# A change to a kernel

A Trainium2 kernel in raw Bass. Each change is traced through the code before it is run; then its result is given, and at the end why.

## The inputs

From the reference program:

~~~python
D_MODEL = 1024
BATCH = 1
SEQ = 512
DEPTH = 1
GRID_W = 64
CTX_LEN = 256
MIX_W = D_MODEL
NA_HEADS = 8
NA_HEAD_DIM = 64
NA_W = NA_HEADS * NA_HEAD_DIM
NA_KH = 8
NA_KW = 16
SGU_GROUPS = 8
SGU_W = MIX_W - NA_W
SGU_GROUP_DIM = SGU_W // SGU_GROUPS
SGU_CHUNK = 128
IN_COLS = 3 * NA_W + 2 * SGU_W
N_GROUPS = 4
EXPERTS_PER_GROUP = 4
N_EXPERTS = N_GROUPS * EXPERTS_PER_GROUP
TOP_K = 2
D_EXPERT = D_MODEL // 2
N_MOD = 6
EPS = 1e-6
DEPTH_2 = 2
D_MIX = D_MODEL
D_CONV = D_MIX // 4
D_LRU = D_MIX // 4
D_ATTN = D_MIX // 2
CONV_KERNEL = 31
LRU_HEADS = 4
LRU_HEAD_DIM = D_LRU // LRU_HEADS
LRU_CONV = 4
LRU_C = 8.0
HEAD_DIM = 64
N_Q_HEADS = D_ATTN // HEAD_DIM
N_KV_HEADS = 2
GQA_REP = N_Q_HEADS // N_KV_HEADS
KV_DIM = N_KV_HEADS * HEAD_DIM
WINDOW = 128
BLOCK = 128
REL_BUCKETS = 32
REL_MAX_DIST = 128
D_FF = 2816
ALPHA = (2.0 * DEPTH_2) ** 0.25
BETA = (8.0 * DEPTH_2) ** -0.25
LN_EPS = 1e-5
D_IN = 2 * D_CONV + 2 * D_LRU + D_ATTN + 2 * KV_DIM
def setup_inputs(seed=0):
    out = dict(first_inputs(seed))
    for name, value in second_inputs(seed + 1).items():
        if name != "x":
            out[name + "_2"] = value
    return out
def setup_inputs(seed=0):
    import zlib
    import numpy as np
    out = dict(_drawn_inputs(seed))
    spreads = {}
    factors = {'q_gain': 8.0,
     'k_gain': 8.0,
     'rpb': 8.0,
     'sgu_ln': 200.0,
     'sgu_b': 200.0,
     'out_gain': 16.587,
     'rg_b': 200.0,
     're_b': 200.0,
     'conv_dw_b_2': 8.0,
     'conv_ln_g_2': 3.138,
     'conv_ln_b_2': 8.0,
     'lru_conv_b_2': 3.857,
     'lru_ba_2': 64.0,
     'lru_bx_2': 31.638,
     'attn_sinks_2': 23.436,
     'rg_w': 2.889,
     're_w': 3.533,
     'w1': 2.746,
     'rel_bias_2': 2.782}
    for name, (base, spread) in spreads.items():
        noise = np.random.default_rng([zlib.crc32(name.encode()), seed]).standard_normal(out[name].shape)
        drawn = base * np.exp(spread * noise) if base else spread * noise
        out[name] = __import__('jax').numpy.asarray(drawn.astype(out[name].dtype))
    for name, factor in factors.items():
        out[name] = (out[name] * factor).astype(out[name].dtype)
    return out
~~~

## The kernel

This version passes the check below. Parts that the changes do not touch are left out, as marked.

~~~python
import concourse.bass as bass
from concourse import mybir
from contextlib import ExitStack
import numpy as np
import math
f32 = mybir.dt.float32
f32r = mybir.dt.float32r
ALU = mybir.AluOpType
ACT = mybir.ActivationFunctionType
AX = mybir.AxisListType
ds = bass.ds
P = 128
SEQ = 512
D = 1024
KC = D // P
TB = SEQ // P
HALF = 512
LAYERS = 2
D_FF = 2816
FC = D_FF // P
# ... lines 21 to 34 left out
NEG = -1e30
# ... lines 36 to 38 left out
CTX = 256
CB_ = CTX // P
EPS = 1e-6
NCOL = 5
NB_ROWS = 8
GRID = 64
KW = 16
RP = 2 * GRID - 1
NDR = 15
WCOLS = 32
QCOLS = 16
WIN = NB_ROWS * WCOLS
W_FROM = [0, 8, 24, 32]
W_KIND = [0, 1, 1, 2]
GROUPS, EPG, EXPERTS = 4, 4, 16
# ... lines 54 to 59 left out
    def __init__(self, at, pairs=0):
        self.at, self.pairs, self.slot = at, pairs, at % 2
# ... lines 62 to 67 left out
        self.nc, self.A, self.PS = nc, A, PS
        self.rows = nc.dram_tensor("dist_rows", [QH, P, DIST], f32, kind="Internal").ap()
        self.bucket_hot, self.relb = room[0:32, 0, 0:DIST], room[0:32, 0, DIST:DIST + QH]
        self.mask, self.by_dist = room[:, 0, HALF:HALF + DIST], room[:, 1, 0:DIST]
        self.wide = room[0:32, 1, HALF:HALF + P]
        self.loaded, self.widened, self.product, self.ready, self.stored = [sem("dist_" + n) for n in ("loaded", "widened", "product", "ready", "stored")]
# ... lines 74 to 94 left out
def shared(nc, ctx):
    S = Shared()
    sb = lambda n, shape, dt=f32: ctx.enter_context(nc.sbuf_tensor(n, shape, dt))
    sem = lambda n: ctx.enter_context(nc.semaphore(n))
    S.xtok = sb("xtok", [P, TB, D])
    S.xT_hi = sb("xT_hi", [P, KC, SEQ], f32r)
    S.xT_lo = sb("xT_lo", [P, KC, SEQ], f32r)
    S.raw = sb("w_raw", [P, 4, D])
    S.whi = sb("w_part_hi", [P, 2, D], f32r)
    S.wlo = sb("w_part_lo", [P, 2, D], f32r)
    S.ident = sb("identity", [P, P])
    S.PS = ctx.enter_context(nc.psum_tensor("PS", [P, 8, 512], f32))
    S.w_loaded = [sem("w_loaded0"), sem("w_loaded1")]
    S.w_hi, S.w_lo, S.w_used = sem("w_hi_ready"), sem("w_lo_ready"), sem("w_used")
    return S
def first_block(nc, ctx0, S, A, stop=None):
    xtok, xT_hi, xT_lo, raw, whi, wlo, ident, PS = S.xtok, S.xT_hi, S.xT_lo, S.raw, S.whi, S.wlo, S.ident, S.PS
# ... lines 112 to 114 left out
    def sem(n):
        own_sems.append(nc.alloc_semaphore(n))
        return own_sems[-1]
# ... lines 118 to 136 left out
    XT = (xT_hi, xT_lo)
# ... lines 138 to 140 left out
    ssum = sb(ctx, "sum_of_squares", [P, 8])
    tmp = sb(ctx, "evac_tmp1", [P, 2, SEQ])
    out_gT = sb(ctx, "out_gainT", [P, KC])
    v_rows = nc.dram_tensor("v_rows", [SEQ, HALF], f32, kind="Internal").ap()
# ... lines 145 to 163 left out
    late_rows = nc.dram_tensor("late_rows", [4, D], f32, kind="Internal").ap()
# ... lines 165 to 176 left out
        def _(sp):
            sp.dma_start(c2[:, :, :], A["cT"]).then_inc(s_c, 16)
            for i, (q0, q1) in enumerate(ADA_LOADS):
                if i == 1:
                    sp.dma_start(xtok[:, :, :], A["x"][0].rearrange("(b p) d -> p b d", p=P)).then_inc(s_x, 16)
                sec, k0 = q0 // KC, q0 % KC
                sp.dma_start(wada[:, q0:q1, :], A["w_ada"][0, k0 * P:(k0 + q1 - q0) * P, sec * D:(sec + 1) * D].rearrange("(k p) n -> p k n", p=P)).then_inc(s_aw[i], 16)
            for n in range(2):
                w_in_tile(sp, n)
            sp.dma_start(xn[:, TB:, :], A["ctx"][0].rearrange("(b p) d -> p b d", p=P)).then_inc(s_ctx, 16)
        @block.gpsimd
        def _(pool):
            nc.gpsimd.memset(sc4[:, :, 2:4], 0.0)
            nc.gpsimd.memset(eps6[:, :], EPS)
            pool.drain().then_inc(s_rps, 1)
# ... lines 192 to 301 left out
    HC = (hc_hi, hc_lo)
    def chunk(i):
        kc, of_ctx = i % KC, i // KC
        src = PS[:, 4 + kc // 2, kc % 2 * CTX:(kc % 2 + 1) * CTX] if of_ctx else PS[:, kc, :]
# ... lines 306 to 308 left out
        src, b, s, (hi, _), full = chunk(i)
# ... lines 310 to 315 left out
        nc.scalar.activation(hi, src, ACT.Identity, bias=b, scale=s).then_inc(hi1, 1)
    def modulate_dve(dve, i):
        src, b, s, (hi, lo), full = chunk(i)
# ... lines 319 to 371 left out
        def _(pool):
            nc.gpsimd.memset(ones_p[:, :], 1.0)
            pool.drain().then_inc(s_rps, 1)
            pool.wait_ge(tr1, 2 * KC - len(EARLY))
            pool.wait_ge(evac1, 2)
            pool.dma_start(nbt[:, :, :], A["rpb_windows"]).then_inc(s_tab, 16)
            pool.wait_ge(s_tab, 16)
            pool.wait_ge(evac1, 5)
            pool.dma_start(v_rows.rearrange("(b p) d -> p b d", p=P), v_tok[:, 0:TB, :]).then_inc(s_vst, 16)
            pool.drain()
            for h in range(8):
                nc.gpsimd.memset(q_own[own[1 - h % 2], h, :].bitcast(f32), 0.0)
            for c in range(4):
                pool.wait_ge(ev_a, c + 1)
                for p in range(2):
                    nc.gpsimd.tensor_copy(q_own[own[p], 2 * c + p, :], q_parts[own[p], 2 * c + p, :])
            pool.wait_ge(s_vst, 16)
# ... lines 389 to 583 left out
    S.distance_rows = DistanceRows(nc, raw, sem, A, PS)
# ... lines 585 to 622 left out
        def _(sp):
            S.distance_rows.loads(sp)
            for b in range(2):
                value_rows(sp, b)
            sp.dma_start(ga_row[:, :], late_rows[3, :].partition_broadcast(P)).then_inc(s_lst, 16)
            S.distance_rows.stores(sp)
            for n in range(2):
                w_out_tile(sp, n)
            sp.wait_ge(s_z, 1)
            sp.dma_start(ys[MIN_BLOCKS * P:, :].rearrange("(j p) d -> p j d", p=P),
                         vs[:, 0:2, :].rearrange("p a n -> p (a n)").unsqueeze(1).to_broadcast([P, MAX_BLOCKS - MIN_BLOCKS, D])).then_inc(s_zd, 16)
            sp.wait_ge(s_zd, 16)
            sp.wait_ge(s_lst, 80)
# ... lines 636 to 804 left out
    with nc.Block() as block:
        @block.gpsimd
        def _(pool):
            nc.gpsimd.memset(sqb[:, 0:2, :], 0.0).then_inc(s_z2, 1)
            pool.wait_ge(s_z2, 1)
            pool.dma_start(xs_rows.rearrange("(j p) d -> p j d", p=P),
                           sqb[:, 0:2, :].rearrange("p a n -> p (a n)").unsqueeze(1).to_broadcast([P, MAX_BLOCKS + 1, D])).then_inc(s_xsz, 16)
            pool.wait_ge(s_xsz, 16)
        @block.sync
        def _(sp):
            for n in range(2, 8):
                w_out_tile(sp, n)
            for k, row in enumerate((1, 0)):
                sp.wait_ge(w_lo, N_WIN + 7 + k)
                sp.dma_start(raw[:, k, :], late_rows[row, :].partition_broadcast(P)).then_inc(s_late_in, 16)
            sp.wait_ge(s_late_in, 32)
# ... lines 821 to 894 left out
        def _(pe):
            def transposes(i):
                kc = MERGE_ORDER[i]
                src = ug if kc >= 4 else ona
# ... lines 899 to 932 left out
    hf = sb(moe, "h_ffn", [P, TB, D])
    slots = sb(moe, "slots", [P, 2, TB])
    slot_i = sb(moe, "slot_index", [P, 2, TB], mybir.dt.int32)
    gates = sb(moe, "gates", [P, 2, TB])
    gf_row = sb(moe, "gf_row", [P, D])
    plan = sb(moe, "plan", [P, 32], mybir.dt.int32)
    RAW, PART, FIRST, NT = 12, 6, 8, 12
    raw_more = sb(moe, "expert_w_raw", [P, RAW - 4, D])
    e_ld = [sem(f"ex_loaded{k}") for k in range(RAW)]
    def e_raw(s):
        s %= RAW
        if 4 <= s < 8:
            return raw[:, (s - 2) % 4, :]
        return raw_more[:, s if s < 4 else s - 4, :]
    def load_up(sp, s, e, n):
        src = A["w1" if n < 4 else "w3"][0, e, n % 4 * 2 * P:(n % 4 + 1) * 2 * P, :].rearrange("a (p k) n -> p (a k) n", p=P)
        sp.dma_start(e_raw(s).rearrange("p (a n) -> p a n", n=D_EXP), src).then_inc(e_ld[s % RAW], 16)
    def load_down(sp, s, e, k):
        src = A["w2"][0, e, k * P:(k + 1) * P, :].rearrange("a (k p) n -> p (a k) n", p=P)
        sp.dma_start(e_raw(s).rearrange("p (a n) -> p a n", n=D), src).then_inc(e_ld[s % RAW], 16)
    xs_tok = sb(moe, "slot_tokens", [P, D])
    flat_hi, flat_lo = (t[:, :, :].rearrange("p k n -> p (k n)").rearrange("p (s n) -> p s n", n=D) for t in (xT_hi, xT_lo))
    def part(flat, more, s):
        s %= PART
        return more[:, s, :] if s < 2 else flat[:, s - 2, :]
    e_whi = lambda s: part(flat_hi, whi, s)
    e_wlo = lambda s: part(flat_lo, wlo, s)
    e_hi, e_lo, e_used, e_sc, e_xs, e_xt, e_xh, e_xl, e_sl, e_hd, e_tr, e_hh, e_hl, e_y, e_st, e_all = [
        sem("ex_" + n) for n in ("hi", "lo", "used", "rows_scattered", "rows_loaded", "rows_tr", "rows_hi", "rows_lo", "silu", "hid", "tr",
                                 "hT_hi", "hT_lo", "y", "store", "all_stored")]
    e_half, e_half_hi, e_half_lo = [sem("ex_first_half_" + n) for n in ("tr", "hi", "lo")]
    class At:
        def __init__(self, j, n, back=0, turns=None):
            self.first = isinstance(j, int) and j == back
            self.n = n
            self.slot = n if self.first else FIRST + n
            turns = turns if turns is not None else 0 if self.first else j - (1 + back)
            done = n + 1 if self.first else FIRST + n + 1
            self.done = turns * NT + done
            self.free = turns * NT + (done - PART)
            self.loads = turns * 16 + 16 * (self.slot // RAW + 1)
    def tail(engine):
        near, last = [engine.value_load(plan[0:1, at:at + 1], min_val=EXPERTS - 2, max_val=MAX_BLOCKS) for at in (26, 25)]
# ... lines 976 to 978 left out
    def expert_lo(t):
        nc.vector.wait_ge(e_hi, t.done)
        nc.vector.tensor_tensor(e_wlo(t.slot), e_raw(t.slot), e_whi(t.slot).bitcast(f32), ALU.subtract).then_inc(e_lo, 1)
    def scatter(i):
        k, b = i // TB, i % TB
        nc.gpsimd.indirect_dma_start(out=xs_rows[:, :], out_offset=bass.IndirectOffsetOnAxis(ap=slot_i[:, k, b:b + 1], axis=0), in_=hf[:, b, :], in_offset=None).then_inc(e_sc, 16)
    rt = ExitStack()
    shf_row, scf_row = raw[:, 1, :], raw[:, 0, :]
    gf_loaded = sem("gf_row_loaded")
    hfT = sb(rt, "hfT", [P, KC, SEQ])
    hf_hi, hf_lo = sb(rt, "h_ffn_hi", [P, TB, D], f32r), sb(rt, "h_ffn_lo", [P, TB, D], f32r)
    in_first = sb(rt, "first_slots_hot", [P, TB, P], f32r)
    rw = sb(rt, "router_w", [P, KC, 20])
    rbT = sb(rt, "router_b", [20, 1])
    lower = sb(rt, "before", [P, P])
    ones = sb(rt, "ones_rt", [P, P])
    first4 = sb(rt, "first4", [P, 4])
    jrow = sb(rt, "block_numbers", [P, P])
    lgT = sb(rt, "logitsT", [20, SEQ])
    SETS = TB * (1 + GROUPS)
    r80 = sb(rt, "r80", [P, 6, SETS, 4])
    top = sb(rt, "set_tops", [P, 4, SETS])
    r1 = sb(rt, "r1", [P, 4, TB])
    r16 = sb(rt, "r16", [P, 8, TB, 16])
    unit16 = sb(rt, "ones_row", [P, 16])
    cnt = sb(rt, "counts", [P, 6, 16])
    jk = sb(rt, "slot_constants", [P, 2, 16])
    over = sb(rt, "over", [P, 16, 3])
# ... lines 1007 to 1214 stand in the diff
    sb(ex, "line_pad_rows", [P, 48])
    yb = sb(ex, "y_buf", [P, D])
    xs_hi = sb(ex, "rows_T_hi", [P, KC, P], f32r)
    xs_lo = sb(ex, "rows_T_lo", [P, KC, P], f32r)
    sl = sb(ex, "silu_e", [P, D_EXP])
    hid = sb(ex, "hidden_e", [P, D_EXP])
    hT_hi = sb(ex, "hidden_T_hi", [P, KE, P], f32r)
# ... lines 1222 to 1232 stand in the diff
        sp.wait_ge(e_sc, 16 * 2 * TB)
        rows(1)
        for k in range(4):
            wait_lo(sp, At(0, k + 4))
            load_down(sp, FIRST + 8 + k, slice(0, 1), k)
        with sp.Fori(2, n_blocks) as j:
            e = sp.value_load(plan[0:1, ds(j, 1)], min_val=0, max_val=EXPERTS - 1)
            for n in range(8):
                wait_lo(sp, At(j, n, 1))
# ... lines 1242 to 1246 left out
            for k in range(4):
                wait_lo(sp, At(j, 8 + k, 1))
                load_down(sp, FIRST + 8 + k, ds(e, 1), k)
        sp.wait_ge(e_xt, n_blocks)
        rows(n_blocks)
        e = sp.value_load(plan[0:1, ds(n_blocks - 1, 1)], min_val=0, max_val=EXPERTS - 1)
        for k in range(4):
            wait_lo(sp, Near(k))
            load_down(sp, FIRST + k, ds(e, 1), k)
        for k in range(4):
# ... lines 1257 to 1272 stand in the diff
            n = t.n
            wait_lo(pe, t)
            for kk in range(2):
                kc = n % 4 * 2 + kk
                last = product(PS[:, 2 + n // 4, :], XS, (slice(None), kc), (e_whi(t.slot), e_wlo(t.slot)), (slice(None), slice(kk * D_EXP, (kk + 1) * D_EXP)), kc == 0, kc == KC - 1)
            last.then_inc(e_used, 1)
        def down(t, k):
            wait_lo(pe, t)
            for h in range(2):
                last = product(PS[:, 6 + h, :], HT, (slice(None), k), (e_whi(t.slot), e_wlo(t.slot)), (slice(None), slice(h * HALF, (h + 1) * HALF)), k == 0, k == KE - 1)
            last.then_inc(e_used, 1)
        def hidden_T(n):
            for k in range(KE):
# ... lines 1286 to 1291 stand in the diff
            if n in (0, 2):
                pe.wait_ge(*((e_half_lo, 1) if n == 0 else (e_xl, 1)))
            up(At(0, n))
            if n == 5:
                rows_T(2, True)
        with pe.Fori(1, n_blocks) as j:
# ... lines 1298 to 1307 left out
            for k in range(KE):
                down(At(j, 8 + k), k)
        pe.wait_ge(e_hd, n_blocks + 1)
        hidden_T(n_blocks)
        pe.wait_ge(e_hl, n_blocks)
        pe.wait_ge(e_y, n_blocks)
# ... lines 1314 to 1319 stand in the diff
        def hi(t):
            act.wait_ge(e_ld[t.slot % RAW], t.loads)
            if not (t.first and t.n < PART):
                act.wait_ge(e_used, t.free)
            nc.scalar.activation(e_whi(t.slot), e_raw(t.slot), ACT.Copy).then_inc(e_hi, 1)
        def rows_hi(n):
            act.wait_ge(e_xt, n)
            nc.scalar.activation(xs_hi[:, :, :].rearrange("p k n -> p (k n)"), PS[:, 0:2, :].rearrange("p a n -> p (a n)"), ACT.Copy).then_inc(e_xh, 1)
        def hidden_hi(n):
            act.wait_ge(e_tr, n)
            nc.scalar.activation(hT_hi[:, :, :].rearrange("p k n -> p (k n)"), PS[:, 4, :], ACT.Copy).then_inc(e_hh, 1)
        def silu(n, t):
            act.wait_ge(e_used, t.done)
            act.wait_ge(e_hd, n)
            nc.scalar.activation(sl[:, :], PS[:, 2, :], ACT.Silu).then_inc(e_sl, 1)
# ... lines 1335 to 1340 stand in the diff
            hi(At(0, n))
        def turn(j, first):
            hi(At(j, 0))
            hi(At(j, 1))
            if first:
                silu(1, At(0, 3))
                for n in range(2, 5):
                    hi(At(j, n))
            act.wait_ge(e_used, At(j, 7, 1).done)
# ... lines 1350 to 1368 left out
        first_tiles()
        send(n_blocks)
# ... lines 1371 to 1376 stand in the diff
            dve.wait_ge(e_xh, n)
            V.tensor_tensor(xs_lo[:, :, :].rearrange("p k n -> p (k n)"), PS[:, 0:2, :].rearrange("p a n -> p (a n)"), xs_hi[:, :, :].rearrange("p k n -> p (k n)").bitcast(f32), ALU.subtract).then_inc(e_xl, 1)
# ... lines 1379 to 1382 left out
        def hidden_lo(n):
            dve.wait_ge(e_hh, n)
            V.tensor_tensor(hT_lo[:, :, :].rearrange("p k n -> p (k n)"), PS[:, 4, :], hT_hi[:, :, :].rearrange("p k n -> p (k n)").bitcast(f32), ALU.subtract).then_inc(e_hl, 1)
        def rows_out(n, done):
            dve.wait_ge(e_used, done)
            dve.wait_ge(e_st, 16 * n)
            V.tensor_tensor(yb[:, :], PS[:, 6:8, :].rearrange("p a n -> p (a n)"), gf_row[:, :], ALU.mult).then_inc(e_y, 1)
# ... lines 1390 to 1392 left out
        for h in range(2):
            dve.wait_ge(*((e_half_hi, 1) if h == 0 else (e_xh, 1)))
# ... lines 1395 to 1400 stand in the diff
            for n in range(5 if first else 2):
                lo(At(j, n))
            hidden(j, At(j, 7, 1))
            rows_lo(j + 1)
            for n in range(5 if first else 2, 7):
                lo(At(j, n))
# ... lines 1407 to 1424 left out
    S.ys, S.slot_i, S.gates = ys, slot_i, gates
    S.experts_sp, S.experts_pool, S.experts_pe, S.experts_act, S.experts_dve = experts_sp, experts_pool, experts_pe, experts_act, experts_dve
# ... lines 1427 to 1431 left out
    S.finish_first = finish
# ... lines 1433 to 1439 left out
CUT = SEQ // 2
# ... lines 1441 to 1445 left out
        self.loads = 16 * (n // 4 + 1) + 16 * turns
        self.used, self.first = used + 4 * turns, first
        self.free = free + 4 * turns if free else None
def second_block(nc, ctx, S, A, out):
    xtok, xT_hi, xT_lo, ident, PS = S.xtok, S.xT_hi, S.xT_lo, S.ident, S.PS
    whi, wlo = S.whi, S.wlo
    def sem(n):
        return ctx.enter_context(nc.semaphore(n))
# ... lines 1454 to 1475 left out
    XT = (xT_hi, xT_lo)
# ... lines 1477 to 1479 left out
    FIRST = [0, 66, 88, 154, 220, 242]
# ... lines 1481 to 1488 left out
    def ffn_tile(s, k, h=None, tail=None, turns=0):
# ... lines 1490 to 1492 left out
        if k < 2 * UP_HEAD:
            at = FC - 12 + 2 * (k - 2)
# ... lines 1495 to 1553 left out
    def sums(b, h):
        at = xtok[:, b, h * HALF:(h + 1) * HALF]
# ... lines 1556 to 1571 left out
    def ln_finish_dve(dve, s, half, rows_done=None):
        at = slice(2 * half, 2 * half + 2)
# ... lines 1574 to 1592 left out
        for kc in (0, 4, 1, 5, 2, 6, 3, 7):
# ... lines 1594 to 1596 left out
    def turn_act(act, s, half, kc):
        src, cols = turned(half, kc)
# ... lines 1599 to 1604 left out
        src, cols = turned(half, kc)
# ... lines 1606 to 1651 left out
                def _(pool):
                    if s == 0:
                        S.experts_pool(pool)
                        for b in range(TB):
                            for k in range(2):
                                nc.gpsimd.indirect_dma_start(out=y_rows[2 * b + k], out_offset=None, in_=S.ys[:, :], in_offset=bass.IndirectOffsetOnAxis(ap=S.slot_i[:, k, b:b + 1], axis=0)).then_inc(y_in[b], 16)
                        nc.gpsimd.memset(eps[:, :], LN_EPS)
                        nc.gpsimd.memset(ones_ch[:, :], 1.0 / 256.0)
                        pool.drain().then_inc(consts_set, 1)
# ... lines 1661 to 1922 left out
                def _(sp):
                    sp.dma_start(small[:, :, 0:42], A["mix_small_2"][l]).then_inc(m["small_loaded"], 16)
                    sp.dma_start(sink_l[:, :], A["attn_sinks_2"][l, :].partition_broadcast(P)).then_inc(m["small_loaded"], 16)
                    for n in (4, 5):
                        load_tile(sp, T(n), mix_src(l, n))
                    sp.dma_start(bias_tab[:, :, :], S.distance_rows.table()).then_inc(m["table_in"], 16)
                    sp.wait_ge(m["pads_set"], l + 1)
                    for ch in range(2):
                        for hh in range(2):
                            for dst, src in ((gate_a, "lru_wa_2"), (gate_x, "lru_wx_2")):
                                sp.dma_start(dst[hh * HD:(hh + 1) * HD, ch, hh * HD:(hh + 1) * HD], A[src][l, 2 * ch + hh]).then_inc(m["gates_loaded"], 16)
                    for n in range(6, N_MIN):
                        load_tile(sp, T(n), mix_src(l, n))
                    norm_rows(sp, s)
                @block.gpsimd
                def _(pool):
                    nc.gpsimd.memset(glu[:, :, 0:CONV_K - 1], 0.0)
                    nc.gpsimd.memset(gate_a[:, :, :], 0.0)
                    nc.gpsimd.memset(gate_x[:, :, :], 0.0)
                    nc.gpsimd.memset(xb[:, :, 0:LRU_K - 1], 0.0)
                    pool.drain()
                    for p in range(2):
                        nc.gpsimd.memset(k_lo[own[1 - p], p, :].bitcast(f32), 0.0)
                    pool.drain().then_inc(m["pads_set"], 1)
# ... lines 1947 to 2166 left out
                def _(sp):
                    for n in range(4):
                        load_tile(sp, Unplaced(TO(0).n + n), mout_src(l, n))
                @block.gpsimd
                def _(pool):
                    nc.gpsimd.tensor_tensor(xc[:, :, :], xc[:, :, :], i_g[:, :, :], ALU.mult).then_inc(m["gated_in"], 1)
# ... lines 2173 to 2319 left out
                def _(sp):
                    for n in range(4, N_MOUT):
                        load_tile(sp, TO(n), mout_src(l, n))
                    ahead.load(sp)
# ... lines 2324 to 2416 left out
    at = np.arange(3 * P)
# ... lines 2418 to 2436 left out
    A = {n: g(n) for n in (
        "x", "ctx", "w_ada", "b_ada", "w_in", "sgu_ln", "w_out", "rg_b", "re_b", "w1", "w3", "w2", "ffn_w_gate_2", "ffn_w_up_2",
        "ffn_w_down_2", "ln_g_2", "ln_b_2", "lru_wa_2", "lru_wx_2", "w_out_2")}
# ... lines 2440 to 2445 left out
    qr, qc, kr, kc = np.ogrid[0:NB_ROWS, 0:QCOLS, 0:NB_ROWS, 0:WCOLS]
# ... lines 2447 to 2449 left out
        at = np.where((col >= start) & (col < start + KW), GRID - 1 + col - QCOLS * b - qc, RP)
# ... lines 2451 to 2466 left out
def build(nc, A, out):
    with ExitStack() as ctx:
        S = shared(nc, ctx)
# ... lines 2470 to 2475 left out
    arrays, A = {}, {}
    for name, a in laid_out(inputs).items():
        arrays["in_" + name] = a
        A[name] = nc.dram_tensor("in_" + name, a.shape, mybir.dt.from_np(a.dtype), kind="ExternalInput").ap()
# ... lines 2480 to 2482 left out
~~~

## The check

Each version is built for the chip and then run in the instruction-level simulator with its race detector on. The run must end, and the outputs must be finite and agree with the reference within bounds. A version can fail by a data race, a semaphore race, a deadlock, NaN or inf, wrong values, a read of memory that it has not written, or a refusal by the build. The simulator fills memory that was never written with NaN and refuses most reads of bytes that still belong to an earlier tile.

## Change 1, to the kernel above

~~~diff
--- before.py
+++ after.py
@@ -1007,208 +1007,202 @@
     jmore = sb(rt, "block_constants", [P, 2, 24])
     bj = sb(rt, "by_block", [P, 24, 16])
     bjf = sb(rt, "by_block_sum", [P, 32])
-    q_ld, q_n, q_tr, q_ev, q_ev_v, q_lgT, q_lgT_out, q_lg, q_e1, q_e2, q_m, q_rk, q_x, q_hh, q_slots, q_in, q_xs = [sem("rt_" + n) for n in (
-        "loaded", "norm", "tr", "evac", "evac_v", "logitsT", "logitsT_out", "logits", "exp_in", "exp_out", "mask", "rank", "ones_set", "rows_hi", "slots", "first_hot", "first_rows")]
-    with nc.Block() as block:
-        @block.sync
-        def _(sp):
-            for d, n in ((rw[:, :, :], "router_w"), (lower[:, :], "before"), (first4[:, :], "first4"), (jrow[:, :], "jrow")):
-                sp.dma_start(d, A[n]).then_inc(q_ld, 16)
-            sp.dma_start(rbT[0:4, :], A["rg_b"][0].unsqueeze(1)).then_inc(q_ld, 16)
-            sp.dma_start(rbT[4:20, :], A["re_b"][0].rearrange("g e -> (g e)").unsqueeze(1)).then_inc(q_ld, 16)
-            for n in range(FIRST - 2):
-                load_up(sp, n, slice(0, 1), n)
-            for n in range(RAW - FIRST):
-                load_up(sp, FIRST + n, slice(1, 2), n)
-            sp.wait_ge(q_n, TB)
-            for n in range(FIRST - 2, FIRST):
-                load_up(sp, n, slice(0, 1), n)
-            sp.dma_start(gf_row[:, :], late_rows[2, :].partition_broadcast(P)).then_inc(gf_loaded, 16)
-        @block.gpsimd
-        def _(pool):
-            nc.gpsimd.memset(ones[:, :], 1.0)
-            nc.gpsimd.memset(unit16[:, :], 1.0)
-            nc.gpsimd.memset(r16[:, 4, 0, :], 0.0)
-            pool.drain().then_inc(q_x, 1)
-            pool.wait_ge(q_slots, 1)
-            for i in range(5):
-                scatter(i)
-        @block.scalar
-        def _(act):
-            def expert_hi(n):
-                t = At(0, n)
-                act.wait_ge(e_ld[t.slot % RAW], t.loads)
-                nc.scalar.activation(e_whi(t.slot), e_raw(t.slot), ACT.Copy).then_inc(e_hi, 1)
-            for kc in range(0, KC, 2):
-                act.wait_ge(q_tr, kc + 1)
-                nc.scalar.activation(hfT[:, kc, :], PS[:, kc, :], ACT.Copy).then_inc(q_ev, 1)
+    q_ld, q_n, q_tr, q_ev, q_ev_v, q_lgT, q_lgT_out, q_lg, q_e1, q_e2, q_m, q_rk, q_x, q_hh, q_slots, q_in, q_xs, q_plan = [sem("rt_" + n) for n in (
+        "loaded", "norm", "tr", "evac", "evac_v", "logitsT", "logitsT_out", "logits", "exp_in", "exp_out", "mask", "rank", "ones_set", "rows_hi", "slots", "first_hot", "first_rows", "plan_set")]
+    def router_sp(sp):
+        for d, n in ((rw[:, :, :], "router_w"), (lower[:, :], "before"), (first4[:, :], "first4"), (jrow[:, :], "jrow")):
+            sp.dma_start(d, A[n]).then_inc(q_ld, 16)
+        sp.dma_start(rbT[0:4, :], A["rg_b"][0].unsqueeze(1)).then_inc(q_ld, 16)
+        sp.dma_start(rbT[4:20, :], A["re_b"][0].rearrange("g e -> (g e)").unsqueeze(1)).then_inc(q_ld, 16)
+        for n in range(FIRST - 2):
+            load_up(sp, n, slice(0, 1), n)
+        for n in range(RAW - FIRST):
+            load_up(sp, FIRST + n, slice(1, 2), n)
+        sp.wait_ge(q_n, TB)
+        for n in range(FIRST - 2, FIRST):
+            load_up(sp, n, slice(0, 1), n)
+        sp.dma_start(gf_row[:, :], late_rows[2, :].partition_broadcast(P)).then_inc(gf_loaded, 16)
+    def router_pool(pool):
+        nc.gpsimd.memset(ones[:, :], 1.0)
+        nc.gpsimd.memset(unit16[:, :], 1.0)
+        nc.gpsimd.memset(r16[:, 4, 0, :], 0.0)
+        pool.drain().then_inc(q_x, 1)
+        pool.wait_ge(q_slots, 1)
+        for i in range(5):
+            scatter(i)
+    def router_act(act):
+        def expert_hi(n):
+            t = At(0, n)
+            act.wait_ge(e_ld[t.slot % RAW], t.loads)
+            nc.scalar.activation(e_whi(t.slot), e_raw(t.slot), ACT.Copy).then_inc(e_hi, 1)
+        for kc in range(0, KC, 2):
+            act.wait_ge(q_tr, kc + 1)
+            nc.scalar.activation(hfT[:, kc, :], PS[:, kc, :], ACT.Copy).then_inc(q_ev, 1)
+        for b in range(TB):
+            act.wait_ge(q_n, b + 1)
+            nc.scalar.activation(hf_hi[:, b, :], hf[:, b, :], ACT.Copy).then_inc(q_hh, 1)
+        act.wait_ge(q_lgT, 1)
+        nc.scalar.activation(lgT[:, :], PS[0:20, 0, :], ACT.Identity, bias=rbT[:, 0:1]).then_inc(q_lgT_out, 1)
+        for n in range(3):
+            expert_hi(n)
+        act.wait_ge(q_e1, 2)
+        nc.scalar.activation(r1[:, 2, :], r1[:, 1, :], ACT.Exp).then_inc(q_e2, 1)
+        nc.scalar.activation(r80[:, 5, 0:TB, :], r80[:, 4, 0:TB, :], ACT.Exp).then_inc(q_e2, 1)
+        for n in range(3, PART):
+            expert_hi(n)
+        for h in range(2):
+            act.wait_ge(q_in, h + 1)
+            nc.scalar.activation(xs_tok[:, h * HALF:(h + 1) * HALF], PS[:, 6 + h, :], ACT.Copy).then_inc(q_xs, 1)
+    def router_pe(pe):
+        for b in range(TB):
+            pe.wait_ge(q_n, b + 1)
+            for kc in range(KC):
+                last = nc.tensor.transpose(PS[:, kc, b * P:(b + 1) * P], hf[:, b, kc * P:(kc + 1) * P], ident[:, :])
+                if b == TB - 1:
+                    last.then_inc(q_tr, 1)
+        pe.wait_ge(q_ld, 96)
+        for kc in range(KC):
+            pe.wait_ge(q_ev_v if kc % 2 else q_ev, kc // 2 + 1)
+            last = nc.tensor.matmul(PS[0:20, 0, :], rw[:, kc, :], hfT[:, kc, :], start=kc == 0, stop=kc == KC - 1)
+        last.then_inc(q_lgT, 1)
+        pe.wait_ge(q_lgT_out, 1)
+        for b in range(TB):
+            last = nc.tensor.transpose(PS[:, 1, b * 20:(b + 1) * 20], lgT[:, b * P:(b + 1) * P], ident[0:20, 0:20])
+        last.then_inc(q_lg, 1)
+        pe.wait_ge(q_x, 1)
+        pe.wait_ge(q_m, 1)
+        masks = r16[:, 2, :, :].rearrange("p b n -> p (b n)")
+        nc.tensor.matmul(PS[:, 4, 0:TB * 16], ones[:, :], masks, start=True, stop=True)
+        nc.tensor.matmul(PS[:, 5, 0:TB * 16], lower[:, :], masks, start=True, stop=True).then_inc(q_rk, 1)
+        pe.wait_ge(q_hh, TB)
+        pe.wait_ge(q_slots, 2)
+        for h in range(2):
             for b in range(TB):
-                act.wait_ge(q_n, b + 1)
-                nc.scalar.activation(hf_hi[:, b, :], hf[:, b, :], ACT.Copy).then_inc(q_hh, 1)
-            act.wait_ge(q_lgT, 1)
-            nc.scalar.activation(lgT[:, :], PS[0:20, 0, :], ACT.Identity, bias=rbT[:, 0:1]).then_inc(q_lgT_out, 1)
-            for n in range(3):
-                expert_hi(n)
-            act.wait_ge(q_e1, 2)
-            nc.scalar.activation(r1[:, 2, :], r1[:, 1, :], ACT.Exp).then_inc(q_e2, 1)
-            nc.scalar.activation(r80[:, 5, 0:TB, :], r80[:, 4, 0:TB, :], ACT.Exp).then_inc(q_e2, 1)
-            for n in range(3, PART):
-                expert_hi(n)
-            for h in range(2):
-                act.wait_ge(q_in, h + 1)
-                nc.scalar.activation(xs_tok[:, h * HALF:(h + 1) * HALF], PS[:, 6 + h, :], ACT.Copy).then_inc(q_xs, 1)
-        @block.tensor
-        def _(pe):
-            for b in range(TB):
-                pe.wait_ge(q_n, b + 1)
-                for kc in range(KC):
-                    last = nc.tensor.transpose(PS[:, kc, b * P:(b + 1) * P], hf[:, b, kc * P:(kc + 1) * P], ident[:, :])
-                    if b == TB - 1:
-                        last.then_inc(q_tr, 1)
-            pe.wait_ge(q_ld, 96)
-            for kc in range(KC):
-                pe.wait_ge(q_ev_v if kc % 2 else q_ev, kc // 2 + 1)
-                last = nc.tensor.matmul(PS[0:20, 0, :], rw[:, kc, :], hfT[:, kc, :], start=kc == 0, stop=kc == KC - 1)
-            last.then_inc(q_lgT, 1)
-            pe.wait_ge(q_lgT_out, 1)
-            for b in range(TB):
-                last = nc.tensor.transpose(PS[:, 1, b * 20:(b + 1) * 20], lgT[:, b * P:(b + 1) * P], ident[0:20, 0:20])
-            last.then_inc(q_lg, 1)
-            pe.wait_ge(q_x, 1)
-            pe.wait_ge(q_m, 1)
-            masks = r16[:, 2, :, :].rearrange("p b n -> p (b n)")
-            nc.tensor.matmul(PS[:, 4, 0:TB * 16], ones[:, :], masks, start=True, stop=True)
-            nc.tensor.matmul(PS[:, 5, 0:TB * 16], lower[:, :], masks, start=True, stop=True).then_inc(q_rk, 1)
-            pe.wait_ge(q_hh, TB)
-            pe.wait_ge(q_slots, 2)
-            for h in range(2):
-                for b in range(TB):
-                    for part in (hf_hi, hf_lo):
-                        last = nc.tensor.matmul(PS[:, 6 + h, :], in_first[:, b, :], part[:, b, h * HALF:(h + 1) * HALF], start=b == 0 and part is hf_hi, stop=b == TB - 1 and part is hf_lo)
-                last.then_inc(q_in, 1)
-        @block.vector
-        def _(dve):
-            V = nc.vector
-            TT, TS, STT = V.tensor_tensor, V.tensor_scalar, V.scalar_tensor_tensor
-            dr = dve.drain
-            V.reciprocal(ssum[:, 0:TB], ssum[:, 0:TB])
+                for part in (hf_hi, hf_lo):
+                    last = nc.tensor.matmul(PS[:, 6 + h, :], in_first[:, b, :], part[:, b, h * HALF:(h + 1) * HALF], start=b == 0 and part is hf_hi, stop=b == TB - 1 and part is hf_lo)
+            last.then_inc(q_in, 1)
+    def router_dve(dve):
+        V = nc.vector
+        TT, TS, STT = V.tensor_tensor, V.tensor_scalar, V.scalar_tensor_tensor
+        dr = dve.drain
+        V.reciprocal(ssum[:, 0:TB], ssum[:, 0:TB])
+        dr()
+        def scaled(b):
+            STT(hf[:, b, :], xtok[:, b, :], ssum[:, b:b + 1], scf_row, ALU.mult, ALU.mult)
+        def shifted(b):
+            TT(hf[:, b, :], hf[:, b, :], shf_row, ALU.add).then_inc(q_n, 1)
+        scaled(0)
+        for b in range(TB):
             dr()
-            def scaled(b):
-                STT(hf[:, b, :], xtok[:, b, :], ssum[:, b:b + 1], scf_row, ALU.mult, ALU.mult)
-            def shifted(b):
-                TT(hf[:, b, :], hf[:, b, :], shf_row, ALU.add).then_inc(q_n, 1)
-            scaled(0)
-            for b in range(TB):
-                dr()
-                if b + 1 < TB:
-                    scaled(b + 1)
-                shifted(b)
-            for kc in range(1, KC, 2):
-                dve.wait_ge(q_tr, kc + 1)
-                V.tensor_copy(hfT[:, kc, :], PS[:, kc, :]).then_inc(q_ev_v, 1)
-            dve.wait_ge(q_ld, 96)
-            TS(jk[:, 0, :], jrow[:, 0:16], float(P), None, ALU.mult)
-            TS(jk[:, 1, :], jrow[:, 0:16], -float(P), float(P * (EXPERTS - 1)), ALU.mult, ALU.add)
-            TS(jmore[:, 0, :], jrow[:, 0:24], -float(EXPERTS), None, ALU.add)
-            STT(jmore[:, 1, :], jrow[:, 0:24], float(EXPERTS), jrow[:, 0:24], ALU.is_lt, ALU.mult)
-            for b in range(TB):
-                dve.wait_ge(q_hh, b + 1)
-                TT(hf_lo[:, b, :], hf[:, b, :], hf_hi[:, b, :].bitcast(f32), ALU.subtract)
-            four = lambda a: a.unsqueeze(2).to_broadcast([P, SETS, 4])
-            lg, hot_1, hot_2, work = [r80[:, k, :, :] for k in range(4)]
-            top_1, top_2, gap, which = [top[:, k, :] for k in range(4)]
-            def first_max(src, best, hot):
-                V.tensor_reduce(best, src, AX.X, ALU.max)
-                dr()
-                TT(work, src, four(best), ALU.is_equal)
-                dr()
-                TT(work, work, first4[:, :].unsqueeze(1).to_broadcast([P, SETS, 4]), ALU.mult)
-                dr()
-                V.tensor_reduce(which, work, AX.X, ALU.max)
-                dr()
-                TT(hot, work, four(which), ALU.is_equal)
-                dr()
-            of_group = lambda t: t.rearrange("p (b s) e -> p b (s e)", b=TB)
-            dve.wait_ge(q_lg, 1)
-            V.tensor_copy(lg.rearrange("p s e -> p (s e)"), PS[:, 1, 0:SETS * 4])
+            if b + 1 < TB:
+                scaled(b + 1)
+            shifted(b)
+        for kc in range(1, KC, 2):
+            dve.wait_ge(q_tr, kc + 1)
+            V.tensor_copy(hfT[:, kc, :], PS[:, kc, :]).then_inc(q_ev_v, 1)
+        dve.wait_ge(q_ld, 96)
+        TS(jk[:, 0, :], jrow[:, 0:16], float(P), None, ALU.mult)
+        TS(jk[:, 1, :], jrow[:, 0:16], -float(P), float(P * (EXPERTS - 1)), ALU.mult, ALU.add)
+        TS(jmore[:, 0, :], jrow[:, 0:24], -float(EXPERTS), None, ALU.add)
+        STT(jmore[:, 1, :], jrow[:, 0:24], float(EXPERTS), jrow[:, 0:24], ALU.is_lt, ALU.mult)
+        for b in range(TB):
+            dve.wait_ge(q_hh, b + 1)
+            TT(hf_lo[:, b, :], hf[:, b, :], hf_hi[:, b, :].bitcast(f32), ALU.subtract)
+        four = lambda a: a.unsqueeze(2).to_broadcast([P, SETS, 4])
+        lg, hot_1, hot_2, work = [r80[:, k, :, :] for k in range(4)]
+        top_1, top_2, gap, which = [top[:, k, :] for k in range(4)]
+        def first_max(src, best, hot):
+            V.tensor_reduce(best, src, AX.X, ALU.max)
             dr()
-            first_max(lg, top_1, hot_1)
-            hot_g = of_group(hot_1)[:, :, 0:4]
-            V.tensor_copy(r16[:, 3, :, :].rearrange("p b (g e) -> p b g e", e=4), hot_g.unsqueeze(3).to_broadcast([P, TB, 4, 4]))
-            STT(r80[:, 4, :, :], hot_1, NEG, lg, ALU.mult, ALU.add)
+            TT(work, src, four(best), ALU.is_equal)
             dr()
-            first_max(r80[:, 4, :, :], top_2, hot_2)
-            for k, hot in ((0, hot_1), (1, hot_2)):
-                TT(r16[:, k, :, :], of_group(hot)[:, :, 4:20], r16[:, 3, :, :], ALU.mult)
-            TT(gap, top_2, top_1, ALU.subtract)
+            TT(work, work, first4[:, :].unsqueeze(1).to_broadcast([P, SETS, 4]), ALU.mult)
             dr()
-            TT(r16[:, 2, :, :], r16[:, 0, :, :], r16[:, 1, :, :], ALU.add)
-            dr().then_inc(q_m, 1)
-            by_set = lambda t: t.rearrange("p (b s) -> p b s", b=TB)
-            TT(r80[:, 5, 0:TB, :], by_set(gap)[:, :, 1:5], hot_g, ALU.mult)
-            TT(r80[:, 4, 0:TB, :], of_group(lg)[:, :, 0:4], by_set(top_1)[:, :, 0:1].to_broadcast([P, TB, 4]), ALU.subtract).then_inc(q_e1, 1)
+            V.tensor_reduce(which, work, AX.X, ALU.max)
             dr()
-            V.tensor_reduce(r1[:, 1, :], r80[:, 5, 0:TB, :], AX.X, ALU.add).then_inc(q_e1, 1)
-            dve.wait_ge(q_rk, 1)
-            of_block = PS[:, 4, 0:TB * 16].rearrange("p (b n) -> p b n", b=TB)
-            earlier = r16[:, 4, :, :]
-            V.tensor_copy(earlier[:, 1, :], of_block[:, 0, :])
+            TT(hot, work, four(which), ALU.is_equal)
             dr()
-            for b in (2, 3):
-                TT(earlier[:, b, :], earlier[:, b - 1, :], of_block[:, b - 1, :], ALU.add)
-                dr()
-            TT(cnt[:, 0, :], earlier[:, 3, :], of_block[:, 3, :], ALU.add)
-            TT(r16[:, 5, :, :], PS[:, 5, 0:TB * 16].rearrange("p (b n) -> p b n", b=TB), earlier, ALU.add)
+        of_group = lambda t: t.rearrange("p (b s) e -> p b (s e)", b=TB)
+        dve.wait_ge(q_lg, 1)
+        V.tensor_copy(lg.rearrange("p s e -> p (s e)"), PS[:, 1, 0:SETS * 4])
+        dr()
+        first_max(lg, top_1, hot_1)
+        hot_g = of_group(hot_1)[:, :, 0:4]
+        V.tensor_copy(r16[:, 3, :, :].rearrange("p b (g e) -> p b g e", e=4), hot_g.unsqueeze(3).to_broadcast([P, TB, 4, 4]))
+        STT(r80[:, 4, :, :], hot_1, NEG, lg, ALU.mult, ALU.add)
+        dr()
+        first_max(r80[:, 4, :, :], top_2, hot_2)
+        for k, hot in ((0, hot_1), (1, hot_2)):
+            TT(r16[:, k, :, :], of_group(hot)[:, :, 4:20], r16[:, 3, :, :], ALU.mult)
+        TT(gap, top_2, top_1, ALU.subtract)
+        dr()
+        TT(r16[:, 2, :, :], r16[:, 0, :, :], r16[:, 1, :, :], ALU.add)
+        dr().then_inc(q_m, 1)
+        by_set = lambda t: t.rearrange("p (b s) -> p b s", b=TB)
+        TT(r80[:, 5, 0:TB, :], by_set(gap)[:, :, 1:5], hot_g, ALU.mult)
+        TT(r80[:, 4, 0:TB, :], of_group(lg)[:, :, 0:4], by_set(top_1)[:, :, 0:1].to_broadcast([P, TB, 4]), ALU.subtract).then_inc(q_e1, 1)
+        dr()
+        V.tensor_reduce(r1[:, 1, :], r80[:, 5, 0:TB, :], AX.X, ALU.add).then_inc(q_e1, 1)
+        dve.wait_ge(q_rk, 1)
+        of_block = PS[:, 4, 0:TB * 16].rearrange("p (b n) -> p b n", b=TB)
+        earlier = r16[:, 4, :, :]
+        V.tensor_copy(earlier[:, 1, :], of_block[:, 0, :])
+        dr()
+        for b in (2, 3):
+            TT(earlier[:, b, :], earlier[:, b - 1, :], of_block[:, b - 1, :], ALU.add)
             dr()
-            TT(over[:, :, :], cnt[:, 0, :].unsqueeze(2).to_broadcast([P, 16, 3]), jk[:, 0, 1:4].unsqueeze(1).to_broadcast([P, 16, 3]), ALU.is_gt)
-            dr()
-            V.tensor_reduce(cnt[:, 1, :], over[:, :, :], AX.X, ALU.add)
-            TT(r16[:, 6, :, :], r16[:, 5, :, :], jk[:, 0, :].unsqueeze(1).to_broadcast([P, TB, 16]), ALU.add)
-            dr()
-            V.tensor_tensor_scan(cnt[:, 2, :], unit16[:, :], cnt[:, 1, :], 0.0, ALU.mult, ALU.add)
-            dr()
-            TT(cnt[:, 3, :], cnt[:, 2, :], cnt[:, 1, :], ALU.subtract)
-            dr()
-            STT(cnt[:, 4, :], cnt[:, 3, :], float(P), jk[:, 1, :], ALU.mult, ALU.add)
-            dr()
-            STT(r16[:, 7, :, :], r16[:, 5, :, :], float(P), cnt[:, 4, :].unsqueeze(1).to_broadcast([P, TB, 16]), ALU.is_ge, ALU.mult)
-            dr()
-            TT(r16[:, 6, :, :], r16[:, 6, :, :], r16[:, 7, :, :], ALU.add)
-            dr()
-            TT(r16[:, 0:2, :, :].rearrange("p k b n -> p k (b n)"), r16[:, 0:2, :, :].rearrange("p k b n -> p k (b n)"),
-               r16[:, 6, :, :].rearrange("p b n -> p (b n)").unsqueeze(1).to_broadcast([P, 2, TB * 16]), ALU.mult)
-            dr()
-            V.tensor_reduce(slots[:, :, :].rearrange("p k b -> p (k b)"), r16[:, 0:2, :, :].rearrange("p k b n -> p (k b) n"), AX.X, ALU.add)
-            dr()
-            V.tensor_copy(slot_i[:, :, :], slots[:, :, :]).then_inc(q_slots, 1)
-            TT(r1[:, 0, :], slots[:, 0, :], slots[:, 1, :], ALU.min)
-            dr()
-            TT(in_first[:, :, :], jrow[:, :].unsqueeze(1).to_broadcast([P, TB, P]), r1[:, 0, :].unsqueeze(2).to_broadcast([P, TB, P]), ALU.is_equal).then_inc(q_slots, 1)
-            TT(bj[:, :, :], cnt[:, 2, :].unsqueeze(1).to_broadcast([P, 24, 16]), jmore[:, 0, :].unsqueeze(2).to_broadcast([P, 24, 16]), ALU.is_le)
-            dr()
-            V.tensor_reduce(bjf[:, 0:24], bj[:, :, :], AX.X, ALU.add)
-            dr()
-            STT(bjf[:, 0:24], bjf[:, 0:24], float(EXPERTS - 1), jmore[:, 1, :], ALU.min, ALU.add)
-            for at, more in ((24, 0), (25, 1), (26, 2)):
-                TS(bjf[:, at:at + 1], cnt[:, 2, 15:16], float(EXPERTS - more), None, ALU.add)
-            dr()
-            TS(bjf[:, 0:24], bjf[:, 0:24], float(EXPERTS - 1), None, ALU.min)
-            dr()
-            V.tensor_copy(plan[:, 0:27], bjf[:, 0:27])
-            for n in range(2):
-                expert_lo(At(0, n))
-            dve.wait_ge(q_e2, 2)
-            V.tensor_reduce(r1[:, 1, :], r80[:, 5, 0:TB, :], AX.X, ALU.add)
-            TS(r1[:, 3, :], r1[:, 2, :], 1.0, None, ALU.add)
-            dr()
-            TT(r1[:, 3, :], r1[:, 3, :], r1[:, 1, :], ALU.mult)
-            dr()
-            V.reciprocal(gates[:, 0, :], r1[:, 3, :])
-            dr()
-            TT(gates[:, 1, :], gates[:, 0, :], r1[:, 2, :], ALU.mult)
-            for n in range(2, 4):
-                expert_lo(At(0, n))
-            dve.wait_ge(gf_loaded, 16)
+        TT(cnt[:, 0, :], earlier[:, 3, :], of_block[:, 3, :], ALU.add)
+        TT(r16[:, 5, :, :], PS[:, 5, 0:TB * 16].rearrange("p (b n) -> p b n", b=TB), earlier, ALU.add)
+        dr()
+        TT(over[:, :, :], cnt[:, 0, :].unsqueeze(2).to_broadcast([P, 16, 3]), jk[:, 0, 1:4].unsqueeze(1).to_broadcast([P, 16, 3]), ALU.is_gt)
+        dr()
+        V.tensor_reduce(cnt[:, 1, :], over[:, :, :], AX.X, ALU.add)
+        TT(r16[:, 6, :, :], r16[:, 5, :, :], jk[:, 0, :].unsqueeze(1).to_broadcast([P, TB, 16]), ALU.add)
+        dr()
+        V.tensor_tensor_scan(cnt[:, 2, :], unit16[:, :], cnt[:, 1, :], 0.0, ALU.mult, ALU.add)
+        dr()
+        TT(cnt[:, 3, :], cnt[:, 2, :], cnt[:, 1, :], ALU.subtract)
+        dr()
+        STT(cnt[:, 4, :], cnt[:, 3, :], float(P), jk[:, 1, :], ALU.mult, ALU.add)
+        dr()
+        STT(r16[:, 7, :, :], r16[:, 5, :, :], float(P), cnt[:, 4, :].unsqueeze(1).to_broadcast([P, TB, 16]), ALU.is_ge, ALU.mult)
+        dr()
+        TT(r16[:, 6, :, :], r16[:, 6, :, :], r16[:, 7, :, :], ALU.add)
+        dr()
+        TT(r16[:, 0:2, :, :].rearrange("p k b n -> p k (b n)"), r16[:, 0:2, :, :].rearrange("p k b n -> p k (b n)"),
+           r16[:, 6, :, :].rearrange("p b n -> p (b n)").unsqueeze(1).to_broadcast([P, 2, TB * 16]), ALU.mult)
+        dr()
+        V.tensor_reduce(slots[:, :, :].rearrange("p k b -> p (k b)"), r16[:, 0:2, :, :].rearrange("p k b n -> p (k b) n"), AX.X, ALU.add)
+        dr()
+        V.tensor_copy(slot_i[:, :, :], slots[:, :, :]).then_inc(q_slots, 1)
+        TT(r1[:, 0, :], slots[:, 0, :], slots[:, 1, :], ALU.min)
+        dr()
+        TT(in_first[:, :, :], jrow[:, :].unsqueeze(1).to_broadcast([P, TB, P]), r1[:, 0, :].unsqueeze(2).to_broadcast([P, TB, P]), ALU.is_equal).then_inc(q_slots, 1)
+        TT(bj[:, :, :], cnt[:, 2, :].unsqueeze(1).to_broadcast([P, 24, 16]), jmore[:, 0, :].unsqueeze(2).to_broadcast([P, 24, 16]), ALU.is_le)
+        dr()
+        V.tensor_reduce(bjf[:, 0:24], bj[:, :, :], AX.X, ALU.add)
+        dr()
+        STT(bjf[:, 0:24], bjf[:, 0:24], float(EXPERTS - 1), jmore[:, 1, :], ALU.min, ALU.add)
+        for at, more in ((24, 0), (25, 1), (26, 2)):
+            TS(bjf[:, at:at + 1], cnt[:, 2, 15:16], float(EXPERTS - more), None, ALU.add)
+        dr()
+        TS(bjf[:, 0:24], bjf[:, 0:24], float(EXPERTS - 1), None, ALU.min)
+        dr()
+        V.tensor_copy(plan[:, 0:27], bjf[:, 0:27]).then_inc(q_plan, 1)
+        for n in range(2):
+            expert_lo(At(0, n))
+        dve.wait_ge(q_e2, 2)
+        V.tensor_reduce(r1[:, 1, :], r80[:, 5, 0:TB, :], AX.X, ALU.add)
+        TS(r1[:, 3, :], r1[:, 2, :], 1.0, None, ALU.add)
+        dr()
+        TT(r1[:, 3, :], r1[:, 3, :], r1[:, 1, :], ALU.mult)
+        dr()
+        V.reciprocal(gates[:, 0, :], r1[:, 3, :])
+        dr()
+        TT(gates[:, 1, :], gates[:, 0, :], r1[:, 2, :], ALU.mult)
+        for n in range(2, 4):
+            expert_lo(At(0, n))
+        dve.wait_ge(gf_loaded, 16)
     rt.close()
     ex = ExitStack()
     KE = D_EXP // P
@@ -1222,11 +1216,13 @@
     hT_lo = sb(ex, "hidden_T_lo", [P, KE, P], f32r)
     XS, HT = (xs_hi, xs_lo), (hT_hi, hT_lo)
     def experts_sp(sp, first_tile):
+        router_sp(sp)
         def rows(j):
             sp.dma_start(xs_tok[:, :], xs_rows[ds(j * P, P), :]).then_inc(e_xs, 16)
         for n in range(RAW - FIRST, FIRST):
             wait_lo(sp, At(0, n - RAW + FIRST))
             load_up(sp, FIRST + n, slice(1, 2), n)
+        sp.wait_ge(q_plan, 1)
         n_blocks = sp.value_load(plan[0:1, 24:25], min_val=EXPERTS, max_val=MAX_BLOCKS)
         Near, Last, before_last = tail(sp)
         sp.wait_ge(e_xt, 1)
@@ -1257,16 +1253,20 @@
             wait_lo(sp, Near(8 + (k + 2) % 4))
             first_tile(k)
     def experts_pool(pool):
+        router_pool(pool)
         for i in range(5, 2 * TB):
             scatter(i)
         pool.wait_ge(e_all, 1)
     def experts_pe(pe):
+        router_pe(pe)
         def rows_T(n, more):
             if more:
                 pe.wait_ge(e_xs, 16 * n - 16)
             for kc in range(KC):
                 if kc == KC // 2 and not more:
                     last.then_inc(e_half, 1)
+                if kc % (KC // 2) == 0 and not more:
+                    pe.wait_ge(q_xs, 2 * kc // KC + 1)
                 last = nc.tensor.transpose(PS[:, kc // 4, (kc % 4) * P:(kc % 4 + 1) * P], xs_tok[:, kc // 2 * 2 * P:(kc // 2 + 1) * 2 * P].rearrange("t (p k) -> t k p", k=2)[:, kc % 2, :], ident[:, :])
             last.then_inc(e_xt, 1)
         def up(t):
@@ -1286,6 +1286,7 @@
                 last = nc.tensor.transpose(PS[:, 4, k * P:(k + 1) * P], hid[:, k * P:(k + 1) * P], ident[:, :])
             last.then_inc(e_tr, 1)
         rows_T(1, False)
+        pe.wait_ge(q_plan, 1)
         n_blocks = pe.value_load(plan[0:1, 24:25], min_val=EXPERTS, max_val=MAX_BLOCKS)
         Near, Last, before_last = tail(pe)
         for n in range(FIRST):
@@ -1314,6 +1315,7 @@
         for k in range(KE):
             down(Last(k), k)
     def experts_act(act, first_tiles):
+        router_act(act)
         def send(n):
             act.wait_ge(e_y, n + 1)
             act.dma_start(ys[ds(n * P - P, P), :], yb[:, :]).then_inc(e_st, 16)
@@ -1335,6 +1337,7 @@
         for h in range(2):
             act.wait_ge(*((e_half, 1) if h == 0 else (e_xt, 1)))
             nc.scalar.activation(xs_hi[:, 4 * h:4 * h + 4, :].rearrange("p k n -> p (k n)"), PS[:, h, :], ACT.Copy).then_inc(e_xh if h else e_half_hi, 1)
+        act.wait_ge(q_plan, 1)
         n_blocks = act.value_load(plan[0:1, 24:25], min_val=EXPERTS, max_val=MAX_BLOCKS)
         Near, Last, before_last = tail(act)
         for n in range(PART, FIRST):
@@ -1371,6 +1374,7 @@
         act.wait_ge(e_st, 16 * n_blocks + 16)
         act.sem_inc(e_all, 1)
     def experts_dve(dve, first_tiles):
+        router_dve(dve)
         V = nc.vector
         lo = expert_lo
         def rows_lo(n):
@@ -1395,6 +1399,7 @@
             V.tensor_tensor(xs_lo[:, 4 * h:4 * h + 4, :].rearrange("p k n -> p (k n)"), PS[:, h, :], xs_hi[:, 4 * h:4 * h + 4, :].rearrange("p k n -> p (k n)").bitcast(f32), ALU.subtract).then_inc(e_xl if h else e_half_lo, 1)
         for n in range(4, FIRST):
             lo(At(0, n))
+        dve.wait_ge(q_plan, 1)
         n_blocks = dve.value_load(plan[0:1, 24:25], min_val=EXPERTS, max_val=MAX_BLOCKS)
         Near, Last, before_last = tail(dve)
         def turn(j, first):
~~~

### Trace

1. Hunk by hunk.
- Semaphore list: adds `q_plan` ("rt_plan_set").
- Router: `with nc.Block()` and its five engine bodies become `router_sp/pool/act/pe/dve`. They use PS banks 0-7, the `rt` buffers, `plan`, `xs_tok` and `hf`. The one new instruction effect is `then_inc(q_plan, 1)` on the `plan` copy.
- `experts_sp`: calls `router_sp`, then `sp.wait_ge(q_plan, 1)` before `value_load`.
- `experts_pool`: calls `router_pool` first.
- `experts_pe`: calls `router_pe`; `rows_T(1, False)` gains `q_xs` waits; a `q_plan` wait comes before `value_load`.
- `experts_act`, `experts_dve`: the router call, plus a `q_plan` wait.

2. What goes with the removed block is the barrier between router and experts. That barrier ordered: (a) `plan` before five `value_load` sites; (b) `xs_tok` before the PE transposes; (c) the last uses of `rt` buffers before writes to `ex` buffers on the same bytes; (d) PSUM reads by the router before expert writes; (e) hf, slots, gates and raw tiles. Each is taken in turn.

3. (a) `plan` has one writer: `V.tensor_copy(plan[:, 0:27], bjf[:, 0:27]).then_inc(q_plan, 1)`. The increment sits on the producing instruction, so it fires at its completion. Readers: SP, PE, ACT and DVE each have `wait_ge(q_plan, 1)` just before reading `plan[0:1, 24:25]`. The entries 25 and 26 in `tail`, and `ds(j, 1)` on SP, follow on the same queue. Pool's printed body loads no plan. One increment, no clear in print, four waits for value 1. This group closes.

4. (b) `xs_tok` is written by ACT: h=0 columns 0-511, `q_xs` 1; h=1 columns 512-1023, `q_xs` 2. In `rows_T(1, False)`, `kc % 4 == 0` holds at kc=0 and kc=4; `2 * kc // KC + 1` gives 0//8+1 = 1 and 8//8+1 = 2. Columns read: kc=0..3 use `kc // 2 * 2 * P` = 0 and 256, so 0-511; kc=4..7 use 512-1023. Each half has its wait. `rows_T(2, True)` skips the new waits and uses `e_xs` 16. The `e_half` increment precedes the second wait and hangs on the kc=3 transpose, so it is not delayed by it.
Does `rows(1)` on SP overwrite `xs_tok` too early? `sp.wait_ge(e_xt, 1)` stands before it, after all eight transposes.

5. (c) `rt.close()` precedes the `ex` allocations, so the bytes are reused, assuming stack order. Per partition: `hfT` 8*512*4 = 16384 B at 0; `hf_hi` 16384-32768; `hf_lo` next. In `ex`: pad 0-192, `yb` 192-4288, `xs_hi` 4288-8384, `xs_lo` 8384-12480, `sl` to 14528, `hid` to 16576, `hT_hi` to 18624, `hT_lo` to 20672. So the printed `ex` buffers lie over `hfT` and the first 4288 bytes of `hf_hi`. Now both are in one block: which order remains?

6. `xs_hi`: ACT writes its first half after `e_half` 1. That increment comes from a PE transpose issued after the router's `hfT` matmuls and the `in_first` matmuls. The Trainium skill's TensorE page states that MATMULs start and complete in program order, so all PE reads of `hfT` have ended. ACT's own `hfT` writes, and DVE's for odd kc, ended before those matmuls through `q_ev` and `q_ev_v`. `xs_lo`: DVE waits `e_half_hi`, which follows `e_half`. Ordered.

7. `hid` (DVE) takes `hf_hi` bytes 16384-16576, and `hT_hi`, `hT_lo` take up to 20672. Readers of `hf_hi` are PE (`in_first` matmuls) and DVE (`hf_lo` subtraction). `hT_hi` waits `e_tr`, a later PE transpose; `hT_lo` waits `e_hh`. PE itself had waited `q_slots` 2, which DVE issues after the subtractions with many drains between. `sl` waits `e_used`, `yb` waits `e_used`: both follow later PE work. No `ex` write can come before the last router use of its bytes.

8. What of second-block buffers laid above `ex`, over `hf_lo`, `in_first` and others? The printed Pool body writes `y_rows`, `eps` and `ones_ch` only after `S.experts_pool(pool)`, which ends with `pool.wait_ge(e_all, 1)`. Whatever precedes the expert calls on the other queues is left out.

9. (d) PSUM. Bank 0: PE transposes of `rows_T` against ACT's read for `lgT`; PE passed `q_lgT_out` 1. Bank 1: DVE copies the logits, and PE passed `q_m`, raised after that copy. Banks 2 and 3: the last router reads are `hfT` evacuations, and PE waited `q_ev`/`q_ev_v` through kc=7 (value 4 each). Banks 4, 5: DVE's reads precede `q_slots` 2, which PE waited for. Banks 6, 7: ACT reads each to fill `xs_tok`; PE passed `q_xs` 2 before any `down`. While ACT reads bank 7, PE writes bank 0; different banks. The skill's PSUM page asks for ordering by bank × quadrant, and these waits supply it.

10. (e) `scatter(5..7)` follow `scatter(0..4)` on Pool, after `q_slots` 1; they read `hf`, already complete because `q_slots` comes later on DVE than the `hf` writes with drains. `gf_row`: `gf_loaded` 16 on DVE. `gates`: DVE writes them and `e_all` is much later. Slots 12-15 loads on SP still carry `wait_lo(At(0, 0..3))`; `e_lo` reaches 4 inside `router_dve`. Slots 6, 7 over `scf_row`, `shf_row` (raw 0, 1): `sp.wait_ge(q_n, TB)`, and the fourth `shifted` is in-queue after every `scaled`.

11. Deadlock? SP: router loads, `q_n` from DVE; then `e_lo` 1-4 from DVE; then `q_plan`. DVE to `q_plan` needs PE `q_rk`, which needs `q_x` and `q_m`. DVE `expert_lo(0..1)` needs `e_hi` 2, which ACT gives before `q_e1`; numbers 2, 3 need `e_hi` 4, after `q_e2`'s producers, which wait only on `q_e1` 2, already raised. ACT's `q_in` 1 needs PE, which needs `q_slots` 2, from DVE before `plan`. PE's new `q_xs` waits need ACT, whose `q_in` 1 and 2 both precede them on PE. ACT then waits `e_half`, which PE gives after `q_xs` 1. ACT `hi(6)` waits `e_used`, from `up(0)`, after PE's `q_plan`. No cycle.

12. Are late-bound names a danger? The router functions run when the experts are called; in the printed lines after the router no name they use (`hfT`, `top`, `over`, `ones`, `SETS`) is rebound, and loop variables are local. `last` in `router_pe` is local. The handles of closed `rt` tensors are used after closing; the Trainium skill does not say how the builder treats that, and the code holds handles as addresses. One more semaphore is added; the total cannot be formed from print.

13. Weighing. Every order the barrier gave has a printed successor: `q_plan` for the plan, `q_xs` for `xs_tok`, PE order plus `e_half` for the overlaid bytes. The riskiest new access is ACT's write of `xs_hi` over `hfT`, closed by `act.wait_ge(*((e_half, 1) if h == 0 else (e_xt, 1)))`. The remaining risk lies in unprinted second-block lines and the use of released tensors. The forecast is a pass.

Verdict before the run: it passes the check (chance of passing: 82 in 100).

### Result

The version passed the check. It also gave the right result on a Trainium2 chip.

## Why change 1 passed

A near version failed with a data race:

~~~text
RaceCondition: Single-core race (core 0)
WRITE(slot_tokens) without proper synchronization with prior op READ(slot_tokens) which is PE instruction #1424, but this WRITE is only synchronized with PE instructions through #1415.
Prior Instruction I-4785 :  PE Matmult out=[dt.float32@PS_set:[[4096, 128], [1, 128]]] in=[dt.float32@identity_set:[[128, 128], [1, 128]], dt.float32@slot_tokens_set:[[1024, 128], [2, 128]]] start_tensor_calc=True stop_tensor_calc=True is_transpose=True tile_size=(128, 128) tile_position=(0, 0) 
[cut]
~~~

From that version to this one:

~~~diff
--- before.py
+++ after.py
@@ -1266,4 +1266,6 @@
                 if kc == KC // 2 and not more:
                     last.then_inc(e_half, 1)
+                if kc % (KC // 2) == 0 and not more:
+                    pe.wait_ge(q_xs, 2 * kc // KC + 1)
                 last = nc.tensor.transpose(PS[:, kc // 4, (kc % 4) * P:(kc % 4 + 1) * P], xs_tok[:, kc // 2 * 2 * P:(kc // 2 + 1) * 2 * P].rearrange("t (p k) -> t k p", k=2)[:, kc % 2, :], ident[:, :])
             last.then_inc(e_xt, 1)
~~~

Removing the router's `with nc.Block()` took away its barrier between ACT's fill of `xs_tok` and PE's transposes in `rows_T(1, False)`. The easiest break is there: ACT writes `xs_tok` in two halves, each ending in `then_inc(q_xs, 1)`, and PE reads it next.

The printed guard is `pe.wait_ge(q_xs, 2 * kc // KC + 1)`. At kc=0 it waits for 1, before columns 0-511 are read; at kc=4 it waits for 2, before columns 512-1023 are read.

The near version lacks just those two lines. Its message pairs a WRITE of `slot_tokens` with a PE READ, a transpose whose input steps by 2, as `rows_T` does. The write was ordered only through PE #1415, the read was #1424. Nine fits: if #1415 is the last matmul of h=0, which raises `q_in` to 1, eight matmuls of h=1 follow and #1424 is the first transpose. Likely, then, the write is ACT's h=0 copy against kc=0; the message does not name the writer.

The rule comes from the message and the code: with no barrier between them, a cross-engine read of a buffer needs a wait that covers the write, such as one on the writer's increment. `plan` is guarded likewise, by `q_plan`. The version with these lines also ran correctly on the chip.

The trace in hindsight. Step 4 decided it: the two `q_xs` waits, 1 at kc=0 and 2 at kc=4, cover the halves that ACT writes, and the near version's race shows what their absence does. Step 2 is false in "five `value_load` sites": four engines read `plan` for `n_blocks`, as step 3 says, and more loads follow on the same queues. No other false step was found on recount; the byte offsets of step 5 (20672 in all, 4288 over `hf_hi`) hold. Step 7's claim on `hid` and step 8 rested on left-out lines, and step 12 on the builder's handling of released tensors. The pass settles those doubts for this version.

To carry over. When a block barrier between two phases is removed, list each buffer the first phase writes and the second reads on another engine, such as `xs_tok` and `plan`, and find a wait that covers the write, such as one on the writer's increment, before the first read of each part.
